# A change to a kernel

A Trainium2 kernel in raw Bass. Each change is traced through the code before it is run; then its result is given, and at the end why.

## The inputs

From the reference program:

~~~python
D_MODEL = 2048
BATCH = 1
SEQ = 256
DEPTH = 2
D_MIX = D_MODEL
D_POOL = D_MIX // 2
POOL_WINDOWS = (2, 4, 8, 16)
N_POOL_GROUPS = len(POOL_WINDOWS)
POOL_C = D_POOL // N_POOL_GROUPS
N_HEADS = 8
NOPE_DIM = 128
ROPE_DIM = 64
V_DIM = 128
D_ATT = N_HEADS * V_DIM
Q_LORA = D_MODEL // 4
KV_LORA = D_MODEL // 4
ROPE_THETA = 10000.0
Q_BLOCK = 128
D_IN = D_POOL + Q_LORA + KV_LORA + ROPE_DIM
D_FF = 5632
CONV_W = 3
PLE_DIM = 256
EPS = 1e-6
kernel_name = 'hybrid_pool_mla_convffn_ple'
_drawn_inputs = setup_inputs
def setup_inputs(seed: int = 0) -> dict:
    key = jax.random.key(seed)
    ks = jax.random.split(key, 24)
    f32 = jnp.float32
    def nrm(k, shape, fan_in):
        return jax.random.normal(k, shape, f32) * (fan_in ** -0.5)
    def gain(k, shape):
        return 1.0 + 0.02 * jax.random.normal(k, shape, f32)
    return {
        'x': jax.random.normal(ks[0], (BATCH, SEQ, D_MODEL), f32),
        'p': jax.random.normal(ks[1], (DEPTH, BATCH, SEQ, PLE_DIM), f32),
        'positions': jnp.broadcast_to(jnp.arange(SEQ, dtype=jnp.int32), (BATCH, SEQ)),
        'norm_mix_g': gain(ks[2], (DEPTH, D_MODEL)),
        'w_in': nrm(ks[3], (DEPTH, D_MODEL, D_IN), D_MODEL),
        'pool_w': nrm(ks[4], (DEPTH, N_POOL_GROUPS, POOL_C, POOL_C), POOL_C),
        'pool_scale': gain(ks[5], (DEPTH, D_POOL)),
        'q_norm_g': gain(ks[6], (DEPTH, Q_LORA)),
        'w_uq': nrm(ks[7], (DEPTH, Q_LORA, N_HEADS * (NOPE_DIM + ROPE_DIM)), Q_LORA),
        'kv_norm_g': gain(ks[8], (DEPTH, KV_LORA)),
        'w_ukv': nrm(ks[9], (DEPTH, KV_LORA, N_HEADS * (NOPE_DIM + V_DIM)), KV_LORA),
        'w_out': nrm(ks[10], (DEPTH, D_MIX, D_MODEL), D_MIX),
        'norm_ffn_g': gain(ks[11], (DEPTH, D_MODEL)),
        'w_up': nrm(ks[12], (DEPTH, D_MODEL, 2 * D_FF), D_MODEL),
        'conv_w': nrm(ks[13], (DEPTH, CONV_W, D_FF), CONV_W),
        'conv_b': 0.01 * jax.random.normal(ks[14], (DEPTH, D_FF), f32),
        'w_down': nrm(ks[15], (DEPTH, D_FF, D_MODEL), D_FF),
        'norm_ple_g': gain(ks[16], (DEPTH, D_MODEL)),
        'w_ple': nrm(ks[17], (DEPTH, PLE_DIM, D_MODEL), PLE_DIM),
        'w_ple_gate': nrm(ks[18], (DEPTH, D_MODEL, D_MODEL), D_MODEL),
        'final_norm_g': gain(ks[19], (D_MODEL,)),
    }
def setup_inputs(seed=0):
    import zlib
    import numpy as np
    out = dict(_drawn_inputs(seed))
    spreads = {}
    factors = {'norm_mix_g': 3.844,
     'pool_scale': 3.944,
     'q_norm_g': 8.0,
     'kv_norm_g': 8.0,
     'norm_ffn_g': 3.499,
     'conv_b': 8.0,
     'norm_ple_g': 8.0,
     'final_norm_g': 2.917}
    for name, (base, spread) in spreads.items():
        noise = np.random.default_rng([zlib.crc32(name.encode()), seed]).standard_normal(out[name].shape)
        drawn = base * np.exp(spread * noise) if base else spread * noise
        out[name] = __import__('jax').numpy.asarray(drawn.astype(out[name].dtype))
    for name, factor in factors.items():
        out[name] = (out[name] * factor).astype(out[name].dtype)
    return out
~~~

## The kernel

This version passes the check below. Parts that the changes do not touch are left out, as marked.

~~~python
from contextlib import ExitStack
import numpy as np
import concourse.bass as bass
from concourse import mybir
P = 128
F32 = mybir.dt.float32
F32R = mybir.dt.float32r
I32 = mybir.dt.int32
ACT = mybir.ActivationFunctionType
ALU = mybir.AluOpType
POOL_WINDOWS = (2, 4, 8, 16)
HEADS, NOPE, ROPE, VDIM = 8, 128, 64, 128
# ... lines 13 to 17 left out
RAW_SLOTS = 4
# ... lines 19 to 22 left out
BLK = 512
LATE = (6, 6, 4)
T_BANKS = 4
# ... lines 26 to 33 left out
    kt = d_model // P
# ... lines 35 to 85 left out
def build(nc, x, p, positions, norm_mix_g, w_in, pool_w, pool_scale, q_norm_g, w_uq, kv_norm_g, w_ukv,
          w_out, norm_ffn_g, w_up, conv_w, conv_b, w_down, norm_ple_g, w_ple, w_ple_gate, final_norm_g, out):
    L, D, _ = w_in.shape
    S = x.shape[1]
# ... lines 90 to 93 left out
    TT = S // P
    plan = layer_plan(D, D_FF)
    N_BLK, UNITS, KT = plan["n_blk"], plan["units"], plan["kt"]
    CH, BL, JB = plan["chunk"], plan["block"], plan["job"]
    CHUNKS, BLOCKS, JOBS = plan["chunks"], plan["blocks"], plan["jobs"]
# ... lines 99 to 102 left out
    SCALE = float(NOPE + ROPE) ** -0.5
    LW = (LORA + ROPE) // 2
# ... lines 105 to 119 left out
    G_MIX, G_FFN, G_PLE = 0, KT, 2 * KT
    POOL_S = 3 * KT
# ... lines 122 to 127 left out
    ROWS_G = 3 * KT + PKT
    with ExitStack() as ctx:
        def sb(name, shape, dt=F32, scope=ctx):
            return scope.enter_context(nc.sbuf_tensor(name, shape, dt))
        def sem(name):
            return ctx.enter_context(nc.semaphore(name))
        sumsq = sb("sumsq", [P, TT, N_BLK])
        sumsq_lat = sb("sumsq_lat", [P, 2, TT])
        rstds = sb("rstds", [P, 6, TT])
        rstd = {n: rstds[:, i, :] for i, n in enumerate(("mix", "q", "kv", "ffn", "ple", "final"))}
        band_lo = sb("band_lo", [P, len(POOL_WINDOWS), 16], F32R)
# ... lines 139 to 145 stand in the diff
        ident = sb("ident", [P, P])
        mask = sb("mask", [P, 2 * P])
        band_hi = sb("band_hi", [P, len(POOL_WINDOWS), 3 * P], F32R)
        k_hi = sb("k_hi", [P, S], F32R)
# ... lines 150 to 152 left out
        prm_all = sb("prm_all", [P, L + 1, N_PRM])
        prm = prm_all[:, L, :]
        part = sb("part", [P, TT, 2])
        mean = sb("mean", [P, TT])
# ... lines 157 to 159 left out
        mx, nmx, psums, prec = (soft[:, i] for i in range(4))
        with ExitStack() as scope:
            rows_g = sb("rows_g", [ROWS_G, L, P], scope=scope)
            rows_c = [sb(f"rows_c{i}", [2 * FKT, L, P], scope=scope) for i in range(2)]
# ... lines 164 to 173 left out
        with ExitStack() as scope:
            with ExitStack() as early:
                lat = sb("lat", [P, 2, TT, BLK], scope=early)
                kr_tok = sb("kr_tok", [P, TT, P], scope=early)
                kr_in = sb("kr_in", [P, TT, ROPE], scope=early)
                kr_tmp = sb("kr_tmp", [P, 2, TT, ROPE // 2], scope=early)
                sq_lat = sb("sq_lat", [P, TT, BLK], scope=early)
            with ExitStack() as early:
                qr_tok = sb("qr_tok", [P, TT, BLK], scope=early)
                qr_tmp = sb("qr_tmp", [P, 2, BLK // 2], scope=early)
# ... lines 184 to 186 left out
            with ExitStack() as early:
                up_ = (sb("upool_hi", [P, TT, BLK], F32R, scope=early),
                       sb("upool_lo", [P, TT, BLK], F32R, scope=early))
            prob = sb("prob", [P, 2, 3 * P], scope=scope)
            pt = (sb("pt_hi", [P, 3 * P], F32R, scope=scope), sb("pt_lo", [P, 3 * P], F32R, scope=scope))
        with ExitStack() as scope:
# ... lines 193 to 197 left out
            gt = (sb("gt_hi", [P, 4, S], F32R, scope=scope), sb("gt_lo", [P, 4, S], F32R, scope=scope))
            p_tok = sb("p_tok", [P, TT, PLE], scope=scope)
            ppt = (sb("ppt_hi", [P, 2, S], F32R, scope=scope), sb("ppt_lo", [P, 2, S], F32R, scope=scope))
            sq_h = sb("sq_h", [P, TT, BLK], mybir.dt.bfloat16, scope=scope)
# ... lines 202 to 209 stand in the diff
        first_landed = sem("first_landed")
        slot_seen = sem("slot_seen")
        scores_seen = sem("scores_seen")
        hi_done = sem("hi_done")
        lo_done = sem("lo_done")
        w_used = sem("w_used")
        pair_ready = sem("pair_ready")
        acc_free = [sem(f"acc_free{i}") for i in range(2)]
# ... lines 218 to 226 left out
        fin_landed = sem("fin_landed")
        stored = sem("stored")
# ... lines 229 to 233 left out
        h_ready = sem("h_ready")
        sq_done = sem("sq_done")
# ... lines 236 to 269 left out
        g_lo = sem("g_lo")
        p_hi = sem("p_hi")
        ple_step = sem("ple_step")
        fin_done = sem("fin_done")
# ... lines 274 to 286 stand in the diff
            return m % HALF_SLOTS
        def span(m):
            i = m // 2 - CH["ckr"]
            n = LATE[i % len(LATE)] // 2 * LW if 0 <= i < 2 * len(LATE) else HALF
            return (m % 2) * n, n
        def block_ready(eng, l, b, v=None):
            base = l * (2 * CHUNKS) if v is None else l * (2 * CHUNKS) + v * UNIT_HALVES
            eng.wait_ge(w_used, base + (HALF_SLOTS + LAST[b] + 1))
        def halves_used(eng, l, m, v=None):
            base = l * (2 * CHUNKS) if v is None else l * (2 * CHUNKS) + v * UNIT_HALVES
            eng.wait_ge(w_used, base + (HALF_SLOTS + m + 1))
        def scalar_of(col):
            return prm[:, col:col + 1]
        def load_x(eng, j):
            cols = slice(j * BLK, (j + 1) * BLK)
            eng.dma_start(h[:, :, cols], x.rearrange("o (t p) n -> p (o t) n", p=P)[:, :, cols]).then_inc(
# ... lines 303 to 305 left out
        def _(sp):
            def load(l, c, pieces):
                slot = c % RAW_SLOTS
                sp.wait_ge(lo_done, 2 * CHUNKS * l + 2 * c + 2)
                sp.sem_inc(slot_seen, 1)
                src, width, shape = pieces
                dst = raw[:, slot, 0:width]
                if shape is not None:
                    dst = dst.rearrange("p (a b) -> p a b", b=shape)
                sp.dma_start(dst, src).then_inc(raw_landed[slot], 16)
            def load_first(l):
                sp.wait_ge(lo_done, 2 * CHUNKS * l + 2)
                sp.sem_inc(slot_seen, 1)
# ... lines 319 to 330 left out
            for l in range(L):
# ... lines 332 to 367 left out
                def load_at(l, c, before, pieces):
                    slot = c % RAW_SLOTS
                    sp.wait_ge(lo_done, 2 * CHUNKS * l + 2 * before + 2 * c + 2)
                    sp.sem_inc(slot_seen, 1)
                    src, width, shape = pieces
                    sp.dma_start(raw[:, slot, 0:width].rearrange("p (a b) -> p a b", b=shape),
                                 src).then_inc(raw_landed[slot], 16)
                c = gate_up(l, 0, c)
                with sp.Fori(1, UNITS) as u:
                    before = (u - 1) * UNIT_CHUNKS
                    n = c
                    for col in (0, D_FF):
                        for k in range(KT // 4):
# ... lines 381 to 389 left out
                for i in range(2):
                    load(l, c, (rows(w_ple, l, 0, 2, i * 2 * BLK, 2 * BLK), CHUNK, 2 * BLK))
                    c += 1
                    for j in (2 * i, 2 * i + 1):
                        for k in range(KT // 4):
                            load(l, c, square(w_ple_gate, l, k, j * BLK))
# ... lines 396 to 406 stand in the diff
            def step(ins):
                n[0] += 1
                ins.then_inc(pool_setup, 1)
# ... lines 410 to 413 left out
            for i, value in enumerate((1.0 / D, 1.0 / LORA, EPS, -0.5, 0.5)):
# ... lines 415 to 448 left out
            for c0, g in ((G_Q, q_norm_g), (G_KV, kv_norm_g)):
                pool.dma_start(prm_all[:, 0:L, c0:c0 + LKT], g.rearrange("l (p k) -> p l k", k=LKT)).then_inc(
# ... lines 451 to 462 left out
            def factor(done, src, dst, n_terms, step0, halved=False):
                k = 0
                pool.wait_ge(rstd_done, done + 1)
                if src.shape[-1] == N_BLK and len(src.shape) == 3:
                    pool.tensor_tensor(part[:, :, :], src[:, :, 0:2], src[:, :, 2:4], ALU.add).then_inc(rstd_step, 1)
                    pool.wait_ge(rstd_step, step0 + 1)
                    pool.tensor_tensor(mean[:, :], part[:, :, 0], part[:, :, 1], ALU.add).then_inc(rstd_step, 1)
                    pool.wait_ge(rstd_step, step0 + 2)
                    k, src = 2, mean[:, :]
                pool.tensor_tensor(mean[:, :], src, consts[:, n_terms, :], ALU.mult).then_inc(rstd_step, 1)
                pool.wait_ge(rstd_step, step0 + k + 1)
                pool.tensor_tensor(mean[:, :], mean[:, :], consts[:, C_EPS, :], ALU.add).then_inc(rstd_step, 1)
                pool.wait_ge(rstd_step, step0 + k + 2)
                ins = pool.tensor_tensor(dst[:, :], mean[:, :], consts[:, C_POWER, :], ALU.pow)
                if halved:
                    ins.then_inc(rstd_step, 1)
                    pool.wait_ge(rstd_step, step0 + k + 3)
                    ins = pool.tensor_tensor(dst[:, :], dst[:, :], consts[:, C_HALF, :], ALU.mult)
# ... lines 481 to 483 left out
            for l in range(L):
                pool.wait_ge(sq_done, TT * (3 * N_BLK * l + SQ + 2))
                factor(5 * l + 0, sumsq[:, :, :], rstd["mix"], C_D, STEPS * l)
                pool.wait_ge(sq_lat_done, 2 * TT * l + TT)
                factor(5 * l + 1, sumsq_lat[:, 0, :], rstd["q"], C_LORA, STEPS * l + 4)
# ... lines 489 to 491 left out
                factor(5 * l + 2, sumsq_lat[:, 1, :], rstd["kv"], C_LORA, STEPS * l + 6)
                pool.wait_ge(sq_done, TT * (3 * N_BLK * l + SQ + N_BLK + 2))
                factor(5 * l + 3, sumsq[:, :, :], rstd["ffn"], C_D, STEPS * l + 8)
                block_ready(pool, l, BL["ffn"])
                pool.dma_start(p_tok[:, :, :], p_v[bass.ds(l, 1)].rearrange("l p t n -> p (l t) n")).then_inc(
                    p_landed, 16)
                pool.wait_ge(g_hi, UNITS * l + UNITS)
                pool.tensor_tensor(xa[1][:, 0:4, :], conv[:, :, :], xa[0][:, 0:4, :].bitcast(F32),
# ... lines 500 to 514 stand in the diff
            for dst, a, b, op in ((part[:, :, 0], sumsq[:, :, 0], sumsq[:, :, 1], ALU.add),
                                  (part[:, :, 1], part[:, :, 0], sumsq[:, :, 2], ALU.add),
                                  (part[:, :, 0], part[:, :, 1], consts[:, C_D, :], ALU.mult),
                                  (part[:, :, 1], part[:, :, 0], consts[:, C_EPS, :], ALU.add)):
                pool.tensor_tensor(dst, a, b, op).then_inc(rstd_step, 1)
# ... lines 520 to 526 stand in the diff
        def _(act):
            copy = nc.scalar.activation
            act.dma_start(rows_g[0:KT], norm_mix_g.rearrange("l (k p) -> k l p", p=P)).then_inc(mix_landed, 16)
            load_x(act, 0)
            for i, g in ((1, norm_ffn_g), (2, norm_ple_g)):
                act.dma_start(rows_g[KT * i:KT * (i + 1)], g.rearrange("l (k p) -> k l p", p=P)).then_inc(
# ... lines 533 to 535 left out
            def split(l, m):
                c = m // 2
                if m % (2 * CHUNKS) == 0:
                    act.wait_ge(first_landed, l * 16 + (m // (2 * CHUNKS) * 16 + 16))
                else:
                    act.wait_ge(raw_landed[c % RAW_SLOTS],
                                l * (CHUNKS // RAW_SLOTS * 16) + (c // RAW_SLOTS * 16 + 16))
                act.wait_ge(w_used, l * (2 * CHUNKS) + m + 1)
                at, n = span(m)
                copy(w_hi[:, half_of(m), 0:n], raw[:, c % RAW_SLOTS, at:at + n], ACT.Copy).then_inc(hi_done, 1)
            def steps(l, a, b):
                for m in range(a, b):
                    if l * (2 * CHUNKS) + m + AHEAD < L * (2 * CHUNKS):
                        split(l, m + AHEAD)
            act.sem_inc(sq_done, TT)
            def gained(l, job, dst, kt, gain, done):
                act.wait_ge(t_ready, turned(l, job))
                for i in range(2):
                    ins = copy(dst[0][:, kt + i, :], tps[:, job % T_BANKS, i * S:(i + 1) * S], ACT.Copy,
                               scale=scalar_of(gain + i))
# ... lines 556 to 564 left out
            def angles():
                act.wait_ge(dve_setup, DVE_REDUCED)
                copy(sin[:, :, :], red[:, 0], ACT.Sin).then_inc(act_setup, 1)
                copy(cos[:, :, :], red[:, 1], ACT.Sin).then_inc(act_setup, 1)
                copy(table_word[:, :], inv_freq[:, 0:1], ACT.Tanh)
            def squares(l, j, number):
                if number != 0:
                    act.wait_ge(h_ready, 3 * N_BLK * l + N_BLK + number)
                for t in range(TT):
                    if number == 0 and t == 0:
                        act.wait_ge(h_part, l + 1)
                    elif number == 0:
                        act.wait_ge(h_ready, 3 * N_BLK * l + N_BLK)
                    act.wait_ge(sq_done, TT * (3 * N_BLK * l + SQ + number) + t + 1)
                    copy(sq_h[:, t, :], h[:, t, j * BLK:(j + 1) * BLK], ACT.Square,
                         accum_out=sumsq[:, t, j:j + 1]).then_inc(sq_done, 1)
            def last_tanh(l, t):
                b = BL["ple"] + 2 * N_BLK - 1
                if t == 0:
                    act.wait_ge(first_rows, l + 1)
                    act.wait_ge(h_ready, 3 * N_BLK * l + N_BLK + 2 * N_BLK + N_BLK - 2)
                else:
                    block_ready(act, l, b)
                copy(sg[:, 1, t, :], acc[b % 2][:, t, :], ACT.Tanh, scale=rstd["ple"][:, t:t + 1]).then_inc(
                    acc_free[b % 2], 1)
            def whole(l, b, bank, dst, done):
                copy(dst, acc[b % 2][:, bank, :], ACT.Copy).then_inc(done, 1)
            for l in range(L):
# ... lines 593 to 615 left out
                def latent(i):
                    b = BL["cq"] + 2 * i
                    block_ready(act, l, b)
                    if i == 0:
                        act.wait_ge(rstd_done, 5 * l + 2)
                        for t in range(TT):
                            copy(lat[:, i, t, :], acc[b % 2][:, t, :], ACT.Copy,
                                 scale=rstd["mix"][:, t:t + 1]).then_inc(acc_free[b % 2], 1)
                    else:
                        for t in range(TT):
                            copy(kr_in[:, t, :], acc[b % 2][:, t, KVR:LW], ACT.Copy,
                                 scale=rstd["mix"][:, t:t + 1]).then_inc(kr_out, 1)
                        for t in range(TT):
                            copy(lat[:, i, t, LW:LORA], acc[b % 2][:, t, 0:KVR], ACT.Copy,
                                 scale=rstd["mix"][:, t:t + 1]).then_inc(acc_free[b % 2], 1)
                    for t in range(TT):
# ... lines 632 to 634 left out
                        copy(sq_lat[:, t, :], lat[:, i, t, :], ACT.Square,
                             accum_out=sumsq_lat[:, i, t:t + 1]).then_inc(sq_lat_done, 1)
# ... lines 637 to 645 left out
                for t in range(TT):
                    copy(lat[:, 1, t, 0:LW], acc[b % 2][:, t, 0:LW], ACT.Copy,
                         scale=rstd["mix"][:, t:t + 1]).then_inc(acc_free[b % 2], 1)
# ... lines 649 to 659 left out
                def pooled(i):
                    b = BL["pool"] + i
                    block_ready(act, l, b)
                    for t in range(TT):
                        copy(up_[0][:, t, :], acc[b % 2][:, t, :], ACT.Copy,
                             scale=rstd["mix"][:, t:t + 1]).then_inc(upool_hi, 1)
# ... lines 666 to 710 left out
                def pool_rows(n):
                    b = BL["poolw"] + n
                    block_ready(act, l, b)
                    for k in range(4):
                        kt = 4 * n + k
                        copy(xb[0][:, kt, :], acc[b % 2][:, k // 2, (k % 2) * S:(k % 2 + 1) * S], ACT.Copy,
                             scale=scalar_of(POOL_S + kt)).then_inc(ypool_hi, 1)
                for i in range(HEADS + 2):
# ... lines 719 to 728 left out
                    if i < HEADS:
                        act.wait_ge(s_ready, HEADS * l + i + 1)
                        copy(prob[:, i % 2, 0:P], prob[:, i % 2, 0:P], ACT.Exp, bias=nmx[:, i % 2, 0:1],
                             scale=SCALE, accum_out=psums[:, i % 2, 0:1])
                        copy(prob[:, i % 2, P:3 * P], prob[:, i % 2, P:3 * P], ACT.Exp, bias=nmx[:, i % 2, 1:2],
                             scale=SCALE, accum_out=psums[:, i % 2, 1:2]).then_inc(e_done, 1)
# ... lines 735 to 764 left out
                def unit(l, u, v, with_down):
# ... lines 766 to 781 left out
                    copy(gate_f[:, :, :], conv[:, :, :], ACT.Tanh, scale=0.5).then_inc(tanh_done, 1)
# ... lines 783 to 785 left out
                    copy(up_f[:, :, :], tps[:, :, S:2 * S], ACT.Copy).then_inc(up_lo, 1)
# ... lines 787 to 792 left out
                copy(xa[0][:, 0:4, :], conv[:, :, :], ACT.Copy).then_inc(g_hi, 1)
# ... lines 794 to 799 left out
                copy(ppt[0][:, :, :].rearrange("p a b -> p (a b)"), tps[:, JB["p"] % T_BANKS, :], ACT.Copy).then_inc(
# ... lines 801 to 803 left out
                def pw_out(i):
                    for k in range(2):
# ... lines 806 to 810 left out
                        for t in range(TT):
                            copy(pw[:, i, t, k * BLK:(k + 1) * BLK], acc[b % 2][:, t, :], ACT.Copy).then_inc(
                                acc_free[b % 2], 1)
                def gate_tanh(j):
# ... lines 815 to 819 left out
                    if j >= 2:
                        act.wait_ge(h_ready, 3 * N_BLK * l + N_BLK + 2 * N_BLK + j - 1)
                    for t in range(TT):
                        if j == N_BLK - 1:
                            last_tanh(l, t)
                        else:
                            copy(sg[:, j % 2, t, :], acc[b % 2][:, t, :], ACT.Tanh,
                                 scale=rstd["ple"][:, t:t + 1]).then_inc(acc_free[b % 2], 1)
# ... lines 828 to 847 left out
                if l < L - 1:
                    act.wait_ge(prm_ready, l + 3)
                    for i in range(4):
                        mix_job(l + 1, i)
                steps(l, e0 + 34, e0 + 36)
# ... lines 853 to 879 stand in the diff
            def step(ins):
                n[0] += 1
                ins.then_inc(dve_setup, 1)
            def after():
                dve.wait_ge(dve_setup, n[0])
            dve.sem_inc(h_ready, N_BLK)
            dve.sem_inc(h_part, 1)
            dve.sem_inc(lo_done, 2 * RAW_SLOTS)
            dve.sem_inc(acc_free[0], 2)
# ... lines 889 to 894 left out
            dve.tensor_copy(prm[:, 0:KT], acc[1][:, 0, 0:KT]).then_inc(prm_ready, 1)
            dve.wait_ge(prm_ready, 1)
            def split(l, m, v=None):
                c = m // 2
                if v is None:
                    base = l * (2 * CHUNKS)
                else:
                    base = l * (2 * CHUNKS) + v * UNIT_HALVES
                dve.wait_ge(hi_done, base + (m + 1))
                dve.wait_ge(w_used, base + (m + 1))
                at, n = span(m)
                dve.tensor_tensor(w_lo[:, half_of(m), 0:n], raw[:, c % RAW_SLOTS, at:at + n],
                                  w_hi[:, half_of(m), 0:n].bitcast(F32), ALU.subtract).then_inc(lo_done, 1)
# ... lines 908 to 911 left out
            def lo(dst, src, hi, gain=None):
# ... lines 913 to 915 left out
            def gained(l, job, dst, kt, gain, hi_sem, value):
# ... lines 917 to 928 left out
            def angles():
# ... lines 930 to 945 left out
                parts = [6.28125]
# ... lines 947 to 966 left out
            for l in range(L):
# ... lines 968 to 1136 left out
                def add_block(l, b, j, v, finished):
                    block_ready(dve, l, b, v)
                    for t in range(TT):
                        hb = h[:, t, j * BLK:(j + 1) * BLK]
# ... lines 1141 to 1163 left out
                def unit(l, u, vv, with_down):
# ... lines 1165 to 1204 left out
                    dve.tensor_tensor(gate_f[:, :, :], *by_row(gate_f[:, :, :]), ALU.mult).then_inc(gate_step, 1)
                    go(10, 11)
                    dve.wait_ge(gate_step, 3 * UNITS * l + 3 * u + 3)
                    for ft in range(4):
                        dve.tensor_scalar(conv[:, ft, :], gate_f[:, ft, :], tap(2, ft),
                                          prm[:, bass.ds(4 * u + (BIAS + ft), 1)], ALU.mult,
                                          ALU.add).then_inc(conv_step, 1)
                    go(11, 12)
                    for ft in range(4):
                        dve.wait_ge(conv_step, c0 + (ft + 1))
                        dve.scalar_tensor_tensor(conv[:, ft, 1:S], gate_f[:, ft, 0:S - 1], tap(1, ft), conv[:, ft, 1:S],
                                                 ALU.mult, ALU.add).then_inc(conv_step, 1)
# ... lines 1217 to 1224 left out
                    dve.scalar_tensor_tensor(conv[:, :, :], gate_f[:, :, :], 1.0, conv[:, :, :], ALU.add,
                                             ALU.mult).then_inc(silu_done, 1)
                    go(15, 16)
                    dve.wait_ge(silu_done, 2 * UNITS * l + 2 * u + 1)
                    dve.tensor_tensor(conv[:, :, :], *by_row(conv[:, :, :]), ALU.mult).then_inc(silu_done, 1)
                    def gated():
                        dve.wait_ge(up_lo, UNITS * l + u + 1)
                        dve.tensor_tensor(up_f[:, :, :], tps[:, :, 0:S], up_f[:, :, :], ALU.add).then_inc(up_done, 1)
# ... lines 1233 to 1235 left out
                        dve.scalar_tensor_tensor(conv[:, :, :], up_f[:, :, :], 0.5, conv[:, :, :], ALU.mult,
                                                 ALU.mult).then_inc(g_done, 1)
                    def add_down(j):
# ... lines 1239 to 1242 left out
                        for t in range(TT):
                            hb = h[:, t, j * BLK:(j + 1) * BLK]
                            dve.tensor_tensor(hb, tps[:, 2 * (j - 2) + t, :], hb, ALU.add).then_inc(t_done, 1)
# ... lines 1246 to 1261 left out
                d0 = 2 * (CHUNKS - 4 * N_BLK - 2 - N_BLK)
                e0 = d0 + 2 * N_BLK
                bd = BL["ple"] - N_BLK
                def ple_job(j):
                    for i in (2 * j, 2 * j + 1):
                        gained(l, JB["ple_norm"] + i, xb, 2 * i, G_PLE + 2 * i, hT_hi, 3 * HJ * l + 2 * HJ + i + 1)
# ... lines 1268 to 1270 left out
                lo(two(ppt[1]), tps[:, JB["p"] % T_BANKS, :], two(ppt[0])).then_inc(t_done, P_JOBS)
                steps(l, d0 + 1, d0 + 2)
                for j in range(N_BLK):
                    add_block(l, bd + j, j, None, True)
# ... lines 1275 to 1292 stand in the diff
                        dve.wait_ge(acc_free[b % 2], BLOCKS * l + 2 * (b // 2 + 2))
                    if j % 2 == 0:
                        bp = BL["ple"] + 4 * (j // 2) + 1
                        dve.wait_ge(acc_free[bp % 2], BLOCKS * l + 2 * (bp // 2 + 2))
                    pj = slice((j % 2) * BLK, (j % 2 + 1) * BLK)
                    def opened(t):
                        sgt = sg[:, j % 2, t, :]
                        dve.scalar_tensor_tensor(sgt, sgt, 1.0, pw[:, j // 2, t, pj], ALU.add,
                                                 ALU.mult).then_inc(ple_step, 1)
                    def added(t):
                        hb = h[:, t, j * BLK:(j + 1) * BLK]
                        dve.wait_ge(ple_step, TT * N_BLK * l + TT * j + t + 1)
                        return dve.scalar_tensor_tensor(hb, sg[:, j % 2, t, :], 0.5, hb, ALU.mult, ALU.add)
                    if j < N_BLK - 1:
                        for t in range(TT):
# ... lines 1308 to 1323 stand in the diff
                steps(l, e0 + 12, e0 + 20)
                gate(1)
                steps(l, e0 + 20, e0 + 30)
                gate(2)
                steps(l, e0 + 30, e0 + 34)
                if l < L - 1:
                    dve.tensor_copy(prm, prm_all[:, l + 1, :]).then_inc(prm_ready, 1)
                    dve.wait_ge(prm_ready, l + 3)
                    for i in range(4):
# ... lines 1333 to 1340 stand in the diff
            pe.wait_ge(pool_setup, 9)
            for _ in range(WARM):
                pe.transpose(tps[:, T_BANKS - 1, 0:P], ident[:, :], ident[:, :])
            pe.wait_ge(mix_landed, 16)
            pe.transpose(acc[1][:, 0, 0:KT], rows_g[0:KT, 0, :], ident[0:KT, 0:KT]).then_inc(prm_t, 1)
            def three(dst, a_hi, a_lo, b_hi, b_lo, first, last):
                pe.matmul(dst, a_hi, b_hi, start=first, stop=False)
                pe.matmul(dst, a_lo, b_hi, start=False, stop=False)
                return pe.matmul(dst, a_hi, b_lo, start=False, stop=last)
            def halves(l, m, v=None):
                base = l * (2 * CHUNKS) + (2 * RAW_SLOTS + m + 1) if v is None else \
                    l * (2 * CHUNKS) + v * UNIT_HALVES + (2 * RAW_SLOTS + m + 1)
                pe.wait_ge(lo_done, base)
                return w_hi[:, half_of(m), :], w_lo[:, half_of(m), :]
            def free_acc(l, b, v=None):
                if v is None:
                    pe.wait_ge(acc_free[b % 2], BLOCKS * l + 2 * (b // 2 + 1))
                else:
                    pe.wait_ge(acc_free[b % 2], BLOCKS * l + ACC_UNIT * v + 2 * (b // 2 + 1))
            def square_half(l, m, b, x, kt, first, last, v=None):
                hi, lo = halves(l, m, v)
                if first:
                    free_acc(l, b, v)
                for k in range(2):
                    cols = slice(k * BLK, (k + 1) * BLK)
                    for t in range(TT):
                        tok = slice(t * P, (t + 1) * P)
                        ins = three(acc[b % 2][:, t, :], x[0][:, kt + k, tok], x[1][:, kt + k, tok], hi[:, cols],
                                    lo[:, cols], first and k == 0, last and k == 1)
                ins.then_inc(w_used, 1)
            def square_halves(l, m, b, x, a, z, v=None):
                for i in range(a, z):
                    square_half(l, m + i, b, x, 2 * i, i == 0, i == KT // 2 - 1, v)
# ... lines 1374 to 1378 left out
            def block_split(l, b, v=None):
                if v is None:
                    pe.wait_ge(acc_free[b % 2], BLOCKS * l + 2 * (b // 2 + 2))
                else:
                    pe.wait_ge(acc_free[b % 2], BLOCKS * l + ACC_UNIT * v + 2 * (b // 2 + 2))
# ... lines 1384 to 1403 left out
            for l in range(L):
# ... lines 1405 to 1424 left out
                def late_half(i, blk):
                    hi, lo = halves(l, 2 * CH["ckr"] + 6 * blk + i)
# ... lines 1427 to 1431 left out
                    for k in range(kt, kt + nk):
                        cols = slice((k - kt) * LW, (k - kt + 1) * LW)
                        for t in range(TT):
                            tok = slice(t * P, (t + 1) * P)
# ... lines 1436 to 1621 left out
                def down(m, b, g, v=None, job=None):
                    for i in range(2):
                        hi, lo = halves(l, m + i, v)
                        if i == 0 and job is None:
                            free_acc(l, b, v)
                        for k in range(2):
                            cols = slice(k * BLK, (k + 1) * BLK)
                            for t in range(TT):
                                tok = slice(t * P, (t + 1) * P)
                                ft = 2 * i + k
                                if job is None:
                                    dst = acc[b % 2][:, t, :]
                                elif ft == 0:
                                    dst = new_job(l, job + t, v)
                                else:
                                    dst = tps[:, (job + t) % T_BANKS]
# ... lines 1638 to 1641 left out
                def by_rows(m, bank, a, z, v, cautious=False):
                    for i in range(a, z):
                        hi, lo = halves(l, m + i, v)
                        def wide(ns):
                            for k in range(2):
                                for n in ns:
                                    kt = 2 * i + k
                                    dst = bank(n, kt == 0)
# ... lines 1650 to 1670 left out
                        ins.then_inc(w_used, 1)
                def unit(u, v, with_down):
# ... lines 1673 to 1683 left out
                    else:
                        by_rows(m0, gate_bank, 0, 2, v, True)
                        pe.wait_ge(h_ready, 3 * N_BLK * l + N_BLK + 4)
# ... lines 1687 to 1707 left out
                m, b = 2 * (CH["ple"] - N_BLK), BL["ple"] - N_BLK
                pe.wait_ge(g_lo, UNITS * l + UNITS)
                for j in range(N_BLK):
                    for i in down(m + 2 * j, b + j, xa):
                        if i == 0 and j == 0:
                            pe.wait_ge(p_landed, 16 * l + 16)
                            turn(l, JB["p"], lambda t, n: p_tok[:, t, n * P:(n + 1) * P])
                        elif i == 0:
# ... lines 1716 to 1733 stand in the diff
                jobs_split(l, JB["p"])
                for i in range(2):
                    parts = [halves(l, m), None]
                    for n in range(2):
                        free_acc(l, b + n)
                        cols = slice(n * BLK, (n + 1) * BLK)
                        for k in range(2):
                            if n == 0 and k == 1:
                                parts[1] = halves(l, m + 1)
                            hi, lo = parts[k]
                            for t in range(TT):
                                tok = slice(t * P, (t + 1) * P)
                                ins = three(acc[(b + n) % 2][:, t, :], ppt[0][:, k, tok], ppt[1][:, k, tok],
                                            hi[:, cols], lo[:, cols], k == 0, k == 1)
                            if n == 1:
                                ins.then_inc(w_used, 1)
# ... lines 1750 to 1752 left out
                    if i == 0:
                        pe.wait_ge(h_ready, 3 * N_BLK * l + N_BLK + 2 * N_BLK)
                        turn_h(l, JB["ple_norm"], 6)
                        turn_h(l, JB["ple_norm"], 7)
# ... lines 1757 to 1768 stand in the diff
                                jobs_split(l, JB["ple_norm"] + 7)
                            square_halves(l, m, b, xb, 6, 8)
                        m, b = m + 8, b + 1
_INS = ['x', 'p', 'positions', 'norm_mix_g', 'w_in', 'pool_w', 'pool_scale', 'q_norm_g', 'w_uq', 'kv_norm_g',
# ... lines 1773 to 1787 left out
~~~

## The check

Each version is built for the chip and then run in the instruction-level simulator with its race detector on. The run must end, and the outputs must be finite and agree with the reference within bounds. A version can fail by a data race, a semaphore race, a deadlock, NaN or inf, wrong values, a read of memory that it has not written, or a refusal by the build. The simulator fills memory that was never written with NaN and refuses most reads of bytes that still belong to an earlier tile.

## Change 1, to the kernel above

~~~diff
--- before.py
+++ after.py
@@ -139,7 +139,11 @@
         raw = sb("raw", [P, RAW_SLOTS, CHUNK])
         w_hi = sb("w_hi", [P, HALF_SLOTS, HALF], F32R)
         w_lo = sb("w_lo", [P, HALF_SLOTS, HALF], F32R)
-        x_both = sb("xa", [P, KT, 2, S], F32R)
+        with ExitStack() as early:
+            x_both = sb("xa", [P, KT, 2, S], F32R, scope=early)
+        h_g = sb("h_g", [P, TT, D])
+        fin_g = sb("fin_g", [P, D])
+        sb("below_xb", [P, D])
         xa = (x_both[:, :, 0, :], x_both[:, :, 1, :])
         xb = (sb("xb_hi", [P, KT, S], F32R), sb("xb_lo", [P, KT, S], F32R))
         h = sb("h", [P, TT, D])
@@ -202,8 +206,6 @@
         with ExitStack() as scope:
             pw = sb("pw", [P, 2, TT, 2 * BLK], scope=scope)
             sg = sb("sg", [P, 2, TT, BLK], scope=scope)
-        with ExitStack() as scope:
-            fin_g = sb("fin_g", [P, D], scope=scope)
         acc = [ctx.enter_context(nc.psum_tensor(f"acc{i}", [P, 2, BLK], F32)) for i in range(2)]
         tps = ctx.enter_context(nc.psum_tensor("tps", [P, T_BANKS, BLK], F32))
         raw_landed = [sem(f"raw_landed{i}") for i in range(RAW_SLOTS)]
@@ -274,13 +276,15 @@
         fin_gained = sem("fin_gained")
         fin_wide = sem("fin_wide")
         fin_step = sem("fin_step")
+        fin_last = sem("fin_last")
+        first_cols = sem("first_cols")
+        tanh_cols = sem("tanh_cols")
         first_rows = sem("first_rows")
         h_part = sem("h_part")
         LAT_Q, LAT_KV = 0, LKT
         DIFF = 2 * LKT
         Q_T, K_T = 0, HEADS
         HJ = KT // 2
-        h_g = raw[:, RAW_SLOTS - 1, :].rearrange("p (t n) -> p t n", t=TT)
         SQ = N_BLK - 1
         STEPS = 4 + 2 + 2 + 4 + 5
         def half_of(m):
@@ -396,11 +400,14 @@
                             c += 1
                 assert c == CHUNKS
             o_v = out.rearrange("o (t p) n -> p (o t) n", p=P)
-            for t in range(TT):
-                for j in range(2, N_BLK):
-                    sp.wait_ge(fin_done, (N_BLK - 2) * t + j - 1)
-                    sp.dma_start(o_v[:, t, j * BLK:(j + 1) * BLK], h[:, t, j * BLK:(j + 1) * BLK]).then_inc(stored, 16)
-            sp.wait_ge(stored, 16 * 3 * TT)
+            sp.wait_ge(fin_done, 1)
+            sp.dma_start(o_v[:, 0, 2 * BLK:D], h_g[:, 0, 2 * BLK:D]).then_inc(stored, 16)
+            sp.wait_ge(fin_wide, 1)
+            sp.dma_start(o_v[:, 0, 0:2 * BLK], h_g[:, 0, 0:2 * BLK]).then_inc(stored, 16)
+            for j in range(2, N_BLK):
+                sp.wait_ge(fin_done, j)
+                sp.dma_start(o_v[:, 1, j * BLK:(j + 1) * BLK], h_g[:, 1, j * BLK:(j + 1) * BLK]).then_inc(stored, 16)
+            sp.wait_ge(stored, 16 * 5)
         @block.gpsimd
         def _(pool):
             n = [0]
@@ -500,15 +507,16 @@
                                    ALU.subtract).then_inc(g_lo, 1)
                 pool.wait_ge(sq_done, TT * (3 * N_BLK * l + SQ + 2 * N_BLK + 2))
                 factor(5 * l + 4, sumsq[:, :, :], rstd["ple"], C_D, STEPS * l + 12, halved=True)
-            pool.wait_ge(h_ready, 3 * N_BLK * L + 2)
+            pool.wait_ge(h_ready, 3 * N_BLK * L)
             pool.dma_start(fin_g[:, :], final_norm_g.rearrange("(o n) -> o n", o=1).broadcast_to([P, D])).then_inc(
                 fin_landed, 16)
             pool.wait_ge(fin_landed, 16)
-            pool.wait_ge(h_ready, 3 * N_BLK * L + 3)
-            pool.wait_ge(lo_done, 2 * CHUNKS * L + 2 * RAW_SLOTS)
-            for t in range(TT):
-                pool.tensor_tensor(h_g[:, t, :], h[:, t, 0:2 * BLK], fin_g[:, 0:2 * BLK], ALU.mult).then_inc(
-                    fin_gained, 1)
+            for j in range(N_BLK - 1):
+                pool.wait_ge(h_ready, 3 * N_BLK * L + 1 + j)
+                cols = slice(j * BLK, (j + 1) * BLK)
+                pool.tensor_tensor(h_g[:, :, cols], h[:, :, cols],
+                                   fin_g[:, cols].unsqueeze(1).broadcast_to([P, TT, BLK]), ALU.mult).then_inc(
+                                       fin_gained, 1)
             pool.wait_ge(rstd_done, 5 * L + 1)
             pool.wait_ge(sq_done, TT * (3 * N_BLK * L + SQ + 1))
             k = STEPS * L
@@ -520,7 +528,7 @@
                 k += 1
                 pool.wait_ge(rstd_step, k)
             for t in range(TT):
-                pool.wait_ge(fin_step, t + 1)
+                pool.wait_ge(fin_step, 2 * t + 1)
                 pool.tensor_tensor(rstd["final"][:, t:t + 1], mean[:, t:t + 1], consts[:, C_POWER, t:t + 1],
                                    ALU.pow).then_inc(rstd_done, 1)
         @block.scalar
@@ -853,27 +861,34 @@
                 squares(l + 1, 2, 3 - N_BLK)
                 if l < L - 1:
                     gate_tanh(3)
-            def last_square(t):
-                if t == 0:
-                    act.wait_ge(h_part, L + 1)
-                else:
-                    act.wait_ge(h_ready, 3 * N_BLK * L + N_BLK)
-                act.wait_ge(sq_done, TT * (3 * N_BLK * L + SQ) + t + 1)
-                copy(sq_h[:, t, :], h[:, t, SQ * BLK:D], ACT.Square, accum_out=sumsq[:, t, SQ:SQ + 1]).then_inc(
-                    sq_done, 1)
+            def last_square(number, t, cols, total):
+                act.wait_ge(sq_done, TT * (3 * N_BLK * L + SQ) + number + 1)
+                copy(sq_h[:, t, cols], h[:, t, SQ * BLK:D][:, cols], ACT.Square, accum_out=total).then_inc(sq_done, 1)
+            def last_half_tanh(cols):
+                b = BL["ple"] + 2 * N_BLK - 1
+                return copy(sg[:, 1, 1, cols], acc[b % 2][:, 1, cols], ACT.Tanh, scale=rstd["ple"][:, 1:2])
             def scale_rows(t):
                 act.wait_ge(rstd_done, 5 * L + 2 + t)
-                act.wait_ge(fin_gained, t + 1)
-                copy(h_g[:, t, :], h_g[:, t, :], ACT.Copy, scale=rstd["final"][:, t:t + 1]).then_inc(fin_wide, 1)
-                act.wait_ge(fin_wide, t + 1)
-                act.dma_start(out.rearrange("o (t p) n -> p (o t) n", p=P)[:, t, 0:2 * BLK], h_g[:, t, :]).then_inc(
-                    stored, 16)
+                act.wait_ge(fin_gained, 2)
+                copy(h_g[:, t, 0:2 * BLK], h_g[:, t, 0:2 * BLK], ACT.Copy, scale=rstd["final"][:, t:t + 1]).then_inc(
+                    fin_wide, 1)
+            left, right = slice(0, S), slice(S, BLK)
             last_tanh(L - 1, 0)
-            last_square(0)
-            last_tanh(L - 1, 1)
+            act.wait_ge(h_part, L + 1)
+            last_square(0, 0, slice(0, BLK), sumsq[:, 0, SQ:SQ + 1])
+            act.wait_ge(first_cols, 1)
+            last_half_tanh(left).then_inc(tanh_cols, 1)
             scale_rows(0)
-            last_square(1)
+            block_ready(act, L - 1, BL["ple"] + 2 * N_BLK - 1)
+            last_half_tanh(right).then_inc(tanh_cols, 1)
+            act.wait_ge(h_part, L + 2)
+            last_square(1, 1, left, sumsq[:, 1, SQ:SQ + 1])
+            act.wait_ge(h_ready, 3 * N_BLK * L + N_BLK)
+            last_square(2, 1, right, mx[:, 0, 0:1])
             scale_rows(1)
+            act.wait_ge(fin_wide, TT)
+            act.dma_start(out.rearrange("o (t p) n -> p (o t) n", p=P)[:, 1, 0:2 * BLK], h_g[:, 1, 0:2 * BLK]).then_inc(
+                stored, 16)
         @block.vector
         def _(dve):
             n = [0]
@@ -1275,18 +1290,19 @@
                     steps(l, d0 + 2 + 2 * j, d0 + 3 + 2 * j)
                     ple_job(j)
                     steps(l, d0 + 3 + 2 * j, d0 + 4 + 2 * j)
-                def final_rows(t):
-                    dve.wait_ge(sq_done, TT * (3 * N_BLK * L + SQ + 1) + t + 1)
+                def last_gain(t, cols):
+                    dve.wait_ge(fin_landed, 16)
+                    dve.tensor_tensor(h_g[:, t, cols], h[:, t, cols], fin_g[:, cols], ALU.mult).then_inc(fin_last, 1)
+                def sums(number, total, rest, dst):
+                    dve.wait_ge(sq_done, TT * (3 * N_BLK * L + SQ + 1) + number + 1)
                     dve.wait_ge(rstd_step, STEPS * L + 4)
-                    one = slice(t, t + 1)
-                    dve.scalar_tensor_tensor(mean[:, one], sumsq[:, one, SQ], 1.0 / D, part[:, one, 1], ALU.mult,
-                                             ALU.add).then_inc(fin_step, 1)
-                    dve.wait_ge(fin_landed, 16)
+                    dve.scalar_tensor_tensor(dst, total, 1.0 / D, rest, ALU.mult, ALU.add).then_inc(fin_step, 1)
+                def scaled(t, cols):
                     dve.wait_ge(rstd_done, 5 * L + 2 + t)
-                    for j in range(2, N_BLK):
-                        hb = h[:, t, j * BLK:(j + 1) * BLK]
-                        dve.scalar_tensor_tensor(hb, hb, rstd["final"][:, one], fin_g[:, j * BLK:(j + 1) * BLK],
-                                                 ALU.mult, ALU.mult).then_inc(fin_done, 1)
+                    dve.wait_ge(fin_gained, N_BLK - 1)
+                    dve.wait_ge(fin_last, 1 if t == 0 else 3)
+                    dve.tensor_scalar(h_g[:, t, cols], h_g[:, t, cols], rstd["final"][:, t:t + 1], None,
+                                      ALU.mult).then_inc(fin_done, 1)
                 def gate(j):
                     b = BL["ple"] + 2 + j + 2 * (j // 2)
                     if j < N_BLK - 1:
@@ -1308,16 +1324,34 @@
                             opened(t)
                         for t in range(TT):
                             ins = added(t)
-                    else:
+                    elif l < L - 1:
                         for t in range(TT):
                             dve.wait_ge(acc_free[b % 2], BLOCKS * l + (2 * (b // 2 + 1) + t + 1))
                             opened(t)
                             ins = added(t)
                             if t < TT - 1:
                                 ins.then_inc(h_part, 1)
-                                if l == L - 1:
-                                    dve.wait_ge(h_part, L + 1)
-                                    final_rows(t)
+                    else:
+                        dve.wait_ge(acc_free[b % 2], BLOCKS * l + (2 * (b // 2 + 1) + 1))
+                        opened(0)
+                        added(0).then_inc(h_part, 1)
+                        dve.wait_ge(h_part, L + 1)
+                        last_gain(0, slice(3 * BLK, D))
+                        sums(0, sumsq[:, 0, SQ:SQ + 1], part[:, 0:1, 1], mean[:, 0:1])
+                        for i in range(2):
+                            cols = slice(i * S, (i + 1) * S)
+                            hb = h[:, 1, 3 * BLK + i * S:3 * BLK + (i + 1) * S]
+                            sgt = sg[:, 1, 1, cols]
+                            dve.wait_ge(tanh_cols, i + 1)
+                            dve.scalar_tensor_tensor(sgt, sgt, 1.0, pw[:, 1, 1, BLK + i * S:BLK + (i + 1) * S], ALU.add,
+                                                     ALU.mult).then_inc(ple_step, 1)
+                            dve.wait_ge(ple_step, TT * N_BLK * l + TT * j + i + 2)
+                            ins = dve.scalar_tensor_tensor(hb, sgt, 0.5, hb, ALU.mult, ALU.add)
+                            if i == 0:
+                                ins.then_inc(h_part, 1)
+                                dve.wait_ge(h_part, L + 2)
+                                last_gain(1, slice(3 * BLK, 3 * BLK + S))
+                                scaled(0, slice(2 * BLK, D))
                     ins.then_inc(h_ready, 1)
                 steps(l, e0 + 2, e0 + 12)
                 gate(0)
@@ -1333,8 +1367,14 @@
                         mix_job(l + 1, i)
                 steps(l, e0 + 34, e0 + 36)
                 gate(3)
-            dve.wait_ge(h_ready, 3 * N_BLK * L + N_BLK)
-            final_rows(TT - 1)
+                if l == L - 1:
+                    dve.wait_ge(h_ready, 3 * N_BLK * L + N_BLK)
+                    last_gain(1, slice(3 * BLK + S, D))
+                    sums(1, sumsq[:, 1, SQ:SQ + 1], part[:, 1:2, 1], part[:, 1:2, 0])
+                    dve.wait_ge(fin_step, 2)
+                    sums(2, mx[:, 0, 0:1], part[:, 1:2, 0], mean[:, 1:2])
+                    for j in range(2, N_BLK):
+                        scaled(1, slice(j * BLK, (j + 1) * BLK))
         @block.tensor
         def _(pe):
             pe.sem_inc(w_used, HALF_SLOTS)
@@ -1716,18 +1756,23 @@
                             pe.wait_ge(h_ready, 3 * N_BLK * l + N_BLK + N_BLK + j)
                             turn_h(l, JB["ple_norm"], 2 * j - 2)
                             turn_h(l, JB["ple_norm"], 2 * j - 1)
-                def last_rows(m, b):
+                def last_rows(m, b, i0):
                     for t in range(TT):
                         tok = slice(t * P, (t + 1) * P)
-                        for i in range(5, KT // 2):
-                            hi, lo = halves(l, m + i)
-                            for k in range(2):
-                                cols = slice(k * BLK, (k + 1) * BLK)
-                                kt = 2 * i + k
-                                ins = three(acc[b % 2][:, t, :], xb[0][:, kt, tok], xb[1][:, kt, tok], hi[:, cols],
-                                            lo[:, cols], False, kt == KT - 1)
-                            if t == TT - 1:
-                                ins.then_inc(w_used, 1)
+                        parts = 2 if l == L - 1 and t == TT - 1 else 1
+                        nw = BLK // parts
+                        for c in range(parts):
+                            for i in range(i0, KT // 2):
+                                hi, lo = halves(l, m + i)
+                                for k in range(2):
+                                    cols = slice(k * BLK + c * nw, k * BLK + (c + 1) * nw)
+                                    kt = 2 * i + k
+                                    ins = three(acc[b % 2][:, t, c * nw:(c + 1) * nw], xb[0][:, kt, tok],
+                                                xb[1][:, kt, tok], hi[:, cols], lo[:, cols], False, kt == KT - 1 and c == parts - 1)
+                                if t == TT - 1 and c == parts - 1:
+                                    ins.then_inc(w_used, 1)
+                            if parts == 2 and c == 0:
+                                ins.then_inc(first_cols, 1)
                         if t == 0:
                             ins.then_inc(first_rows, 1)
                 m, b = 2 * CH["ple"], BL["ple"]
@@ -1757,12 +1802,13 @@
                         jobs_split(l, JB["ple_norm"] + 5)
                     for j in range(2):
                         if i == 1 and j == 1:
-                            square_halves(l, m, b, xb, 0, 5)
+                            i0 = 5 if l < L - 1 else 4
+                            square_halves(l, m, b, xb, 0, i0)
                             if l < L - 1:
                                 pe.wait_ge(h_ready, 3 * N_BLK * (l + 1) + 2)
                                 for k in range(4):
                                     turn_h(l + 1, JB["mix"], k)
-                            last_rows(m, b)
+                            last_rows(m, b, i0)
                         else:
                             square_halves(l, m, b, xb, 0, 6)
                             if i == 0 and j == 0:
~~~

### Trace

1. Hunks in order.
- Allocation: `x_both` moves into a closed scope. `h_g` [P,TT,D], `fin_g` [P,D] and `below_xb` [P,D] follow it, and the old `fin_g` scope is removed.
- Semaphores: `fin_last`, `first_cols` and `tanh_cols` are added, and `h_g` no longer views `raw`.
- SP: stores now come from `h_g`, five in all, on `fin_done`, `fin_wide` and `stored`.
- Pool: `fin_g` is loaded earlier, three products go into `h_g` on `fin_gained`, and `fin_step` is waited at 1 and 3.
- ACT: the tail tanh and square of token tile 1 are split into halves. They touch `acc`, `sg`, `sq_h`, `mx` and `sumsq`.
- DVE: `last_gain`, `sums` and `scaled` are added, and gate 3 of the last layer is split.
- PE: `last_rows` takes `i0`, and its last tile runs as two column halves of `acc[b % 2][:, 1, :]`.

2. Space. `x_both` takes 16*2*256*4 = 32768 bytes per partition. The new three take 16384 + 8192 + 8192 = 32768. The overlay is exact and the total does not grow. `h_g` lies on xa tiles kt 0..7 and `fin_g` on kt 8..11.

3. Do the new tiles overwrite xa while it is still read? The `h_ready` baseline is 4 and it rises by 12 per layer. `pool.wait_ge(h_ready, 3 * N_BLK * L)` is 24 for L = 2, which is 12 + 4 + 8. That is the state after the last layer's four down blocks are added. Each add starts with `block_ready(dve, l, b, v)`, a wait on PE's `w_used`, so the PE reads of xa are complete. Pool's own `g_lo` work on `xa[1][:, 0:4, :]` must also be complete, and PE waits for `g_lo` before down. Printed `mix_job` calls for l+1 are under `l < L - 1`. This closes.

4. Pool products. For j = 0, 1, 2 the waits are `h_ready` 25, 26, 27, raised by gates 0, 1, 2. Each product reads `h[:, :, cols]` and `fin_g` after `fin_landed` 16. The broadcast operand is [P,2,512] like the others, and all are in SBUF. `fin_gained` ends at 3. ACT needs columns 0..1023 and waits for 2. DVE needs column block 2 and waits for `N_BLK - 1` = 3. This closes.

5. Does the `sq_done` count fit the three last squares? Call B = TT*(12L+3). The initial increment of TT makes the value B+2 before the first last square.
- Number 0 waits B+1 and leaves B+3. Number 1 waits B+2 and leaves B+4. Number 2 waits B+3 and leaves B+5.
- `sums` waits TT*(12L+4)+number+1, which is B+3, B+4, B+5. Each matches the square it needs.
- `sq_h[:, 1]` was last written by the square that brought the count to B+2, so both halves are ordered behind it.

6. The partial sums. Pool leaves the first three blocks' scaled sum plus EPS in `part[:, :, 1]` at `rstd_step` STEPS*L+4, and DVE waits for it. `sums(1)` writes `part[:, 1:2, 0]`, whose Pool readers ended by that step. `dve.wait_ge(fin_step, 2)` guards the read in `sums(2)`. Pool then waits `2 * t + 1`, so 1 and 3, matching the writes of `mean[:, 0:1]` and `mean[:, 1:2]`. `mx[:, 0, 0:1]` is written by square 2, is ordered by B+5, and its softmax use is much earlier. This closes.

7. DVE gate 3.
- `h_part` starts at 1, reaches L+1 with `added(0)` and L+2 with half 0.
- `ple_step` for j = 3: `opened(0)` gives 7 above the layer base, then half 0 waits `TT*j + 0 + 2` = 8 and half 1 waits 9. Both fit.
- `fin_last` goes 1, 2, 3. `scaled(0, ...)` waits 1 and `scaled(1, ...)` waits 3.
- The `ins` that raises `h_ready` to 12L+4 is half 1's addition.

8. Is there a cycle at the tail? ACT `scale_rows(0)` needs `rstd_done` 5L+2, from Pool, from `fin_step` 1, from DVE `sums(0)`, from square 0, which ACT issued earlier. DVE half 0 needs `tanh_cols` 1, also issued before `scale_rows(0)`. No cycle appears.

9. Stores. SP issues two for tile 0 and two for tile 1, and ACT issues one for tile 1 after `fin_wide` TT. That is 5*16 = 80, equal to `sp.wait_ge(stored, 16 * 5)`. The stored ranges are 2*BLK:D and 0:2*BLK for tile 0, then blocks 2 and 3 and 0:2*BLK for tile 1. Everything is covered.

10. PE weight halves. With `i0` = 4, halves m+4..m+7 are all held until t = 1, c = 1. Half m+7 can be split only if `w_used` reaches m+8 with HALF_SLOTS preset, while PE has released up to m+4, so HALF_SLOTS must be at least 4. The line that sets it is left out, so no fault is claimed here. Each of the four halves is released once, under `c == parts - 1`. The matmul ending c = 0 carries only `first_cols`, so the counts are right.

11. PE columns against ACT. `acc` is [P, 2, BLK] in F32, so one t is 512*4 = 2048 bytes, exactly one PSUM bank. For l = L-1, t = 1, `parts` = 2 and nw = 256.
- c = 0 writes `acc[b % 2][:, 1, 0:256]` with 4*2*3 = 24 matmuls, then `ins.then_inc(first_cols, 1)`.
- c = 1 goes straight on with 24 more into `acc[b % 2][:, 1, 256:512]`. PE has no wait on ACT between them; `halves` waits only on `lo_done`, already met in c = 0.
- ACT runs `act.wait_ge(first_cols, 1)` and then `last_half_tanh(left)`, which reads `acc[b % 2][:, 1, 0:256]`.

12. Are those two ordered? The bytes are disjoint, but the bank and all four quadrants are the same. The only edge is c = 0 to the tanh. `block_ready(act, ...)`, which would wait for c = 1, stands after `scale_rows(0)`, later than this read. The PSUM page of the Trainium skill says a TensorE write and a ScalarE read in one bank and quadrant collide even at disjoint columns. It also says the guard must be by bank, not by address. So c = 1 writes and the left tanh are unordered accesses to one bank.

13. Could other waits separate them in practice? Before the left tanh ACT needs `last_tanh(L-1, 0)`, DVE's `added(0)` and square 0, which start at `first_rows`. PE meanwhile runs 24 matmuls for c = 0 and 24 for c = 1. Nothing requires c = 1 to be finished, so any separation would be timing only. The older tile 0 read was different: it took bank 0 while PE wrote bank 1. The right half is safe, since `block_ready` puts it after PE's last matmul.

14. Weighing. Aliasing, counts, stores and the reduced sums close. The slot count depends on an unseen constant. An open fault is the PSUM bank shared by PE's second column half and ACT's tanh of the first, present on the printed lines whatever the rest does. The forecast is a PSUM bank conflict in the last layer's tail. The remaining doubt is whether the check judges disjoint columns of one bank by bank or by bytes.

Verdict before the run: it fails with a data race (chance of passing: 34 in 100).

### Result

The version failed with a data race.

~~~text
PsumBankConflict: PSUM bank conflict (core 0): Activation READ(acc1) and the earlier PE WRITE(acc1) both use PSUM bank 3, partitions 0-31, and nothing orders them: the earlier instruction is PE instruction #11646 and engine Activation is only synchronized with PE instructions through #11639.
Prior Instruction I-11413 :  PE Matmult wait:S[lo_done]>=774 out=[dt.float32@acc1_set+768:[[1024, 128], [1, 256]]] in=[dt.float32r@w_hi_set+3328:[[6144, 128], [1, 256]], dt.float32r@xb_hi_set+2688:[[4096, 128], [1, 128]]] start_tensor_calc=False stop_tensor_calc=False tile_size=(128, 128) tile_position=(0, 0) 
Current Instruction I-2819 : ACT Activation wait:S[first_cols]>=1 out=[dt.float32@sg_set+1536:[[2048, 128], [1, 256]]] in=[dt.float32@acc1_set+512:[[1024, 128], [1, 256]], 0, dt.float32@rstds_set+9:[[12, 128], [1, 1]], 0] func=ActivationFunctionType.Tanh  update:S[tanh_cols]++1
~~~

## Trying a fix

Steps 11 to 13 found it: the ACT read at `acc1_set+512` is the left tanh. PE #11646, at `acc1_set+768`, belongs to c = 1, beyond #11639, which `first_cols` covers. The tanh needs the wait for the whole bank that `block_ready` already gives the right half.

~~~diff
--- before.py
+++ after.py
@@ -877,8 +877,7 @@
             act.wait_ge(h_part, L + 1)
             last_square(0, 0, slice(0, BLK), sumsq[:, 0, SQ:SQ + 1])
-            act.wait_ge(first_cols, 1)
+            block_ready(act, L - 1, BL["ple"] + 2 * N_BLK - 1)
             last_half_tanh(left).then_inc(tanh_cols, 1)
             scale_rows(0)
-            block_ready(act, L - 1, BL["ple"] + 2 * N_BLK - 1)
             last_half_tanh(right).then_inc(tanh_cols, 1)
             act.wait_ge(h_part, L + 2)
~~~

Both tanh halves now follow PE's last write to the bank, and the tanh, gate and square by halves remain. PE waits for nothing new, so no cycle arises; `first_cols` is still raised but no longer waited for. The right half keeps its order through ACT's program order. The remaining risk is a second fault in the tail of `scaled`, the partial sums or the overlaid `h_g`, which the first run may not have reached. Chance of passing: 86 in 100.

The patched version passed the check.

The run confirms that moving `block_ready` ahead of the left tanh is enough; the patched version was not run on a chip. The patch cures the fault by adding the missing edge. It gives up the overlap of the left tanh with PE's second column half, so PE's column split no longer lets ACT start early. `first_cols` is raised but not waited for, and could be removed. No second fault showed.

## Why change 1 failed

The deciding rule, from the PSUM page of the Trainium skill and from the message, is that accesses of two engines to one bank and quadrant must be ordered, whichever bytes they touch. That page measures a TensorE write against a ScalarE read at disjoint columns as an error with wrong data, so a chip meets the fault when the accesses overlap in time. Before the change, `block_ready` in `last_tanh` preceded the read of tile 1.

The trace in hindsight. The forecast of the trace was right. Steps 11 and 12 decided it: one bank per t, 24 matmuls after `first_cols`, and no edge from them to the left tanh.

Step 1 contains false words. It says of SP's stores "five in all"; SP issues four and ACT the fifth, as step 9 counts. The banks 0 and 1 of step 13 are counted within `acc1`; the message numbers the bank of tile 1 as PSUM bank 3.

Step 10 rested on a left-out constant. The message's row of 6144 elements, at 1024 per half, gives six slots, above the four needed. Step 3 rested partly on left-out PE lines; the aliasing it closed stays in the patched version, which passed. The result also settles the closing doubt: the check judges by bank.

To carry over. When a PSUM tile's computation is split by columns so that a reader can start early, work out which bank each half lies in. Halves of one bank still need the reader ordered against every matmul into that bank and the quadrants that it reads, not only those into its own columns.
